# A change to a kernel

A Trainium2 kernel in raw Bass. Each change is traced through the code before it is run; then its result is given, and at the end why.

## The inputs

From the reference program:

~~~python
D_MODEL = 1024
BATCH = 1
SEQ = 512
DEPTH = 1
D_PLE = 256
HEAD_DIM = 64
ROPE_DIM = HEAD_DIM // 4
ROPE_THETA = 500000.0
N_HEADS_A = 8
N_HEADS_B = 8
WIDTH_A = N_HEADS_A * HEAD_DIM
WIDTH_B = N_HEADS_B * HEAD_DIM
N_IDX_HEADS = 8
IDX_DIM = 64
TOPK_MAX = 256
Q_BLOCK = 128
EPS = 1e-6
NEG = -1e30
SPLITS = (WIDTH_A, HEAD_DIM, HEAD_DIM, WIDTH_A,
          N_IDX_HEADS * IDX_DIM, IDX_DIM, N_IDX_HEADS,
          WIDTH_B, WIDTH_B, WIDTH_B, N_HEADS_B, WIDTH_B)
D_IN = sum(SPLITS)
DEPTH_2 = 2
GRID_W = 64
CTX_LEN = 256
D_MIX = D_MODEL
BRANCH_W = D_MIX // 2
A_HEADS = 8
A_QK = BRANCH_W // (2 * A_HEADS)
A_V = 2 * A_QK
CONV_W = 3
C_HEADS = 8
C_HEAD_DIM = BRANCH_W // C_HEADS
NA_KH = 8
NA_KW = 16
D_GROUPS = 8
D_GROUP_W = BRANCH_W // D_GROUPS
ROPE_BASE = 10000.0
N_EVEN = (DEPTH_2 + 1) // 2
N_ODD = DEPTH_2 // 2
EVEN_IN = 8 * BRANCH_W
ODD_IN = 6 * BRANCH_W
_drawn_inputs = setup_inputs
def setup_inputs(seed=0):
    out = dict(first_inputs(seed))
    for name, value in second_inputs(seed + 1).items():
        if name != "x":
            out[name + "_2"] = value
    return out
def setup_inputs(seed=0):
    import zlib
    import numpy as np
    out = dict(_drawn_inputs(seed))
    spreads = {}
    factors = {'g_post': 13.034,
     'g_ple': 17.108,
     'lam_a_2': 64.0,
     'subln_a_2': 34.301,
     'rpb_c_2': 38.17,
     'b_mod_2': 7.485,
     'norm_pre_2': 2.787,
     'norm_post_2': 3.896}
    for name, (base, spread) in spreads.items():
        noise = np.random.default_rng([zlib.crc32(name.encode()), seed]).standard_normal(out[name].shape)
        drawn = base * np.exp(spread * noise) if base else spread * noise
        out[name] = __import__('jax').numpy.asarray(drawn.astype(out[name].dtype))
    for name, factor in factors.items():
        out[name] = (out[name] * factor).astype(out[name].dtype)
    return out
~~~

## The kernel

This version passes the check below. Parts that the changes do not touch are left out, as marked.

~~~python
from contextlib import ExitStack
import numpy as np
import concourse.bass as bass
from concourse import mybir
F32 = mybir.dt.float32
F32R = mybir.dt.float32r
ALU = mybir.AluOpType
ACT = mybir.ActivationFunctionType
AX = mybir.AxisListType
P = 128
S = 512
L = 256
D = 1024
NK = D // P
ST = S // P
# ... lines 16 to 40 left out
NEAR_FROM = (0, 64, 192, 256)
# ... lines 42 to 47 left out
UNITS = {}
_n = 0
for _name, _k in STREAM:
    UNITS[_name] = list(range(_n, _n + _k))
    _n += _k
N_UNITS = _n
GRANULES = []
# ... lines 55 to 62 left out
N_GRANULES = len(GRANULES)
# ... lines 64 to 106 left out
def lay_out(a):
# ... lines 108 to 111 left out
    part = {n: w[:, o[j]:o[j + 1]] for j, n in enumerate(
        ("qa", "ka", "va", "ga", "qi", "ki", "wi", "qb", "kb", "vb", "fb", "gb"))}
# ... lines 114 to 133 left out
    stream = np.zeros((4 * N_GRANULES, P, 512), f)
# ... lines 135 to 144 left out
        stream[places] = chunks[f"mod{l}_{i}"].reshape(NK, P, 512)
    stream = np.ascontiguousarray(
# ... lines 147 to 165 left out
    for t, first in enumerate(NEAR_FROM):
        q, key = place[P * t:P * t + P, None], place[None, first:first + WINDOW]
# ... lines 168 to 181 left out
class Attention:
# ... lines 183 to 188 left out
    def next_preps(self, i):
        length = 4 if self.maps == 2 else 2 * self.tiles
        group, at = divmod(i, length)
        at -= 1 if self.maps == 2 else 2
        return (group + 1, at) if at in (0, 1) and (group + 1) * length < self.steps else None
def build(nc, dram, out):
    with ExitStack() as ctx:
# ... lines 196 to 200 left out
        XH, XL = (sb(n, [P, NK, S], F32R) for n in ("x_high", "x_low"))
        CH, CL = (sb(n, [P, NK, L], F32R) for n in ("ctx_high", "ctx_low"))
# ... lines 203 to 205 left out
        BH, BL = (sb(n, [P, 4, S], F32R) for n in ("b_high", "b_low"))
        B_BOTH = nc.alloc_sbuf_tensor_at("b_both", [P, 8 * S], dtype=F32R, offset=nc.sbuf_base - 4 * 8 * S)
        KH, KL = (sb(n, [P, 4, S + L], F32R) for n in ("k_high", "k_low"))
        QM = sb("q_masked", [P, 4, 2, S], F32R)
        WH, WL = (sb(n, [P, ROOM, 512], F32R) for n in ("w_high", "w_low"))
        RAW = sb("w_raw", [P, 2, 4, 512])
# ... lines 212 to 229 left out
        CHA, CLA = (t[:, :, :].rearrange("p (a two) n -> p a (two n)", two=2) for t in (CH, CL))
# ... lines 231 to 244 left out
        bank_full = [sem(f"bank_full{b}") for b in range(8)]
        bank_free = [sem(f"bank_free{b}") for b in range(8)]
        raw_in = [sem(f"raw_in{s}") for s in range(2)]
        w_hi, w_lo, w_used = sem("w_hi"), sem("w_lo"), sem("w_used")
        named = {}
        def sig(name):
            if name not in named:
                named[name] = sem(name)
            return named[name]
        def tile_in(t):
            return sig(f"x_in{t}" if t < ST else f"ctx_in{t - ST}")
        before, begun, tile_norm = {}, {}, {}
# ... lines 257 to 277 left out
        PLACE, before_in_place = {}, {}
# ... lines 279 to 288 left out
        fills, count, turn = {}, [0] * 8, {}
        unit_done = {}
        fed, ended = {"i": [], "ab": [], "n": [], "e": []}, {}
        closed, closed_at = [], {}
        def filled(eng, key):
            b, n = fills[key]
            eng.wait_ge(bank_full[b], n + 1)
# ... lines 296 to 299 left out
        def frees(ins, key):
            ins.then_inc(bank_free[fills[key][0]], 1)
# ... lines 302 to 318 left out
        PREPS = {}
# ... lines 320 to 329 left out
        def place_before(name, p):
            p, first = p - 4, PREPS["n"] if name == "n" else 0
# ... lines 332 to 437 left out
        N_G = arena(10240, 4, S)
        N_ROW = GROW[:, :, :].rearrange("p a n -> p (a n)")
        N_BROW, N_NROW = (MA[:, 2 * n:2 * n + 2, :].rearrange("p a n -> p (a n)") for n in range(2))
        N_O = arena(8192, ST, D)
# ... lines 442 to 447 stand in the diff
        def _(pe):
            def open_bank(key, b):
                fills[key] = (b, count[b])
                if count[b]:
                    pe.wait_ge(bank_free[b], count[b])
                if b in tied:
                    pe.wait_ge(*tied.pop(b))
                count[b] += 1
                return BANK[b]
            def open_two(key, b):
                open_bank(key, b)
                if count[b + 1]:
                    pe.wait_ge(bank_free[b + 1], count[b + 1])
                tied[b + 1] = (bank_free[b], count[b])
                return PS[:, 512 * b:512 * b + 1024]
# ... lines 463 to 466 left out
            def next_bank(key):
                n = turn[pool[0]] = turn.get(pool[0], -1) + 1
                return open_bank(key, pool[0][n % len(pool[0])])
            def fills_bank(mm, key):
                mm.then_inc(bank_full[fills[key][0]], 1)
            used, tied, unit_read = [0], {}, set()
            by_k = lambda hi, lo, n: [(hi[:, k, :], lo[:, k, :]) for k in range(n)]
            X, C, B, CA = (by_k(*p) for p in ((XH, XL, NK), (CH, CL, NK), (BH, BL, 4), (CHA, CLA, 4)))
# ... lines 475 to 477 left out
            def tiles(chunk, k, x, c=None, part="xc"):
                units, spec = UNITS[chunk], SPEC[chunk]
                u = units[k]
                pe.wait_ge(w_hi, u + 1)
                pe.wait_ge(w_lo, u + 1)
                wh, wl = PLACE[u]
                mine = [i for i, s in enumerate(spec) if s[0][-1] in part or ("x" in part and s[0][-1] != "c")]
                gives_back = part == "xc" or u in unit_read
                unit_read.add(u)
                for i in mine:
# ... lines 488 to 490 left out
                    first, last = kk == 0, kk == len(units) * len(spec) // n_tiles - 1
                    acc = next_bank(key) if first else BANK[fills[key][0]]
                    hi, lo = (c if kind.endswith("c") else x)[kk]
                    if kind == "fc":
                        one, two = slice(a, a + P), slice(a + P, b)
                        for n, (w, r) in enumerate(((wh, hi), (wh, lo), (wl, hi))):
                            pe.matmul(acc[:, 0:L], w[:, one], r, start=(first and n == 0), stop=False)
                        passes = ((wh[:, two], hi), (wh[:, two], lo), (wl[:, two], hi))
# ... lines 499 to 502 left out
                    else:
                        rows = slice(P * j, P * j + P)
# ... lines 505 to 510 left out
                    if last:
                        fills_bank(mm, key)
                        bk, n = fills[key]
                        if i == mine[-1] and gives_back:
                            unit_done[u] = (bank_full[bk], n + 1)
                    elif i == mine[-1] and gives_back:
                        used[0] += 1
                        mm.then_inc(w_used, 1)
                        unit_done[u] = (w_used, used[0])
                    yield
            def slim(chunk):
                units = UNITS[chunk]
                for part, x in enumerate((X, C)):
                    key = (chunk, part)
                    acc = open_bank(key, 6 + part)
                    for k in range(NK):
                        u = units[k // 4]
                        pe.wait_ge(w_hi, u + 1)
                        pe.wait_ge(w_lo, u + 1)
                        w = slice(P * (k % 4), P * (k % 4) + P)
                        wh, wl = (t[:, w] for t in PLACE[u])
                        hi, lo = x[k]
                        o = acc[:, 0:hi.shape[-1]]
                        for n, (l, r) in enumerate(((wh, hi), (wh, lo), (wl, hi))):
                            mm = pe.matmul(o, l, r, start=k == 0 and n == 0, stop=k == NK - 1 and n == 2)
                        if k == NK - 1:
                            fills_bank(mm, key)
                            closed.append(key)
                            if part:
                                unit_done[u] = (bank_full[fills[key][0]], fills[key][1] + 1)
                        elif part and k == 3:
                            used[0] += 1
                            mm.then_inc(w_used, 1)
                            unit_done[u] = (w_used, used[0])
# ... lines 545 to 548 left out
            def stream(*chunks):
                for chunk in chunks:
                    for k in range(len(UNITS[chunk])):
                        yield from tiles(chunk, k, X)
            def feed(phase, pieces, n):
                before = set(unit_done)
                for _ in range(n):
                    next(pieces, None)
                new = set(unit_done) - before
                fed[phase].append(max(new) if new else (fed[phase] or [-1])[-1])
                for chunk, units in UNITS.items():
                    if units[-1] in new:
                        ended[chunk] = (phase, len(fed[phase]) - 1)
                while closed:
# ... lines 563 to 569 stand in the diff
                    mm = pe.matmul(acc[32 * j:32 * j + 32, :], MX[:, 4 * half + j, :], RAW[:, g % 2, j, :],
                                   start=half == 0, stop=half == 1)
                if half:
                    fills_bank(mm, key)
                else:
                    mm.then_inc(sig("mod_half"), 1)
            def modulate_whole(layer, i, bank):
                key = (f"mod{layer}_{i}", 0)
# ... lines 578 to 584 stand in the diff
                    if not half:
                        mm.then_inc(sig("mod_half"), 1)
                fills_bank(mm, key)
            def turn_row(layer, i, acc):
# ... lines 589 to 592 left out
                fills_bank(mm, ("modT", layer, i))
            def turn_due():
                while due:
                    layer, i = due.pop()
                    turn_row(layer, i, next_bank(("modT", layer, i)))
            def gemm(chunk, x, c=None, ready=None, midway=None, part="xc"):
                n = len(UNITS[chunk])
                for k in range(n):
# ... lines 601 to 604 left out
                        modulate(*GUEST[chunk], int(k > 1))
                    if k == min(3, n - 2):
                        turn_due()
                    if k == 5 and midway:
# ... lines 609 to 642 stand in the diff
                    for t in range(tiles):
                        mm = pe.transpose(acc[:, P * t:P * t + P], src[t][:, P * k:P * k + P], ident)
                    fills_bank(mm, (name, k))
            def turn_pairs(name, src, pairs=range(NK // 2)):
                for p in pairs:
                    acc = next_bank((name, p))
# ... lines 649 to 652 left out
                    fills_bank(mm, (name, p))
            def score_pair(keys, banks, prep, t, kh, kl, more=()):
                pe.wait_ge(sig("qm"), prep + 1)
                qh, ql = (q[:, P * t:P * t + P] for q in query_place(prep))
                accs = [open_bank(key, bank)[:, 0:kh.shape[-1]] for key, bank in zip(keys, banks)]
                passes = [(qh, kh), (ql, kh), (qh, kl)]
                for n, (q, k) in enumerate(passes):
                    for hh, acc in enumerate(accs):
                        rows = half_of(hh)
                        mm = pe.matmul(acc, q[rows, :], k[rows, :], start=n == 0, stop=not more and n == 2)
                        if not more and n == 2:
                            fills_bank(mm, keys[hh])
                qm_last[prep] = keys[-1]
                return accs
            pe.wait_ge(sig("ident_in"), 16)
            accs = [next_bank(("xT", k)) for k in range(NK)]
            for t in range(ST):
                pe.wait_ge(sig("xn"), t + 1)
                for k in range(NK):
                    mm = pe.transpose(accs[k][:, P * t:P * t + P], A_X[:, t, P * k:P * k + P], ident)
                    if t == ST - 1:
                        fills_bank(mm, ("xT", k))
            gemm("keys", X, ready=turned("xT"))
            gemm("qi", X)
            unit("qa", 0, X)
            unit("qa", 1, X)
# ... lines 679 to 681 left out
            acc = next_bank(("vw", 0))
            for t in range(ST):
                mm = pe.transpose(acc[:, P * t:P * t + P], A_KF[:, 1, P * t:P * t + P], ident)
            fills_bank(mm, ("vw", 0))
            pool[0] = ALL
            for k in range(2, NK):
                unit("qa", k, X)
            pe.wait_ge(sig("ki_split"), 2)
            pool[0] = UPPER
            pieces, n_pieces = stream("qb", "kb"), 2 * 4 * NK
            for first in range(0, len(INDEX), 4):
                for i in (first, first + 2):
# ... lines 694 to 707 left out
            def score_both(s):
# ... lines 709 to 721 left out
                accs = score_pair(keys, (s % 3, (s + 1) % 3), prep_of(name, pr), t, kh, kl, more=name == "b")
                if name == "b":
                    for hh, acc in enumerate(accs):
                        rows, head = slice(64 * hh, 64 * hh + 40), 2 * pr + hh
                        pe.matmul(acc, HEAD_R[rows, head:head + 1].broadcast_to((40, P)), CT[rows, 0:w],
                                  start=False, stop=False)
                    for hh, acc in enumerate(accs):
                        fills_bank(pe.matmul(acc[:, P * t:w], IDENT_R, CAUSAL_R, start=False, stop=True), keys[hh])
            def turn_both(s):
# ... lines 731 to 733 left out
                acc = open_bank(key, 3 + s % 2)
                for kt in range(ATT[name].tile(i) + 1):
                    mm = pe.transpose(acc[:, P * kt:P * kt + P], A_P[:, i % 4, P * kt:P * kt + P], ident)
                fills_bank(mm, key)
            def values_both(n):
# ... lines 739 to 746 left out
                acc = open_bank(key, 5)
# ... lines 748 to 753 left out
                fills_bank(mm, key)
            pool[0] = LAST
            pieces = stream(*NARROW)
# ... lines 757 to 766 left out
            gemm("mb0", X)
            gemm("mb1", X)
# ... lines 769 to 771 left out
            def turn_input(k):
                if k == 3:
                    pe.wait_ge(sig("p_in"), 16 * ST)
                    turns("pT", ST, M_PIN, range(2))
# ... lines 776 to 782 stand in the diff
                def ready(k):
                    if k in (1, 2):
                        pool[0] = turning
                        turns(name, ST, src, range(2 * k + 2, 2 * k + 4))
                        pool[0] = summing
                    done(k)
# ... lines 789 to 793 left out
            gemm("pg0", X, ready=behind("x1T", rows_of(M_X), (4, 5), pool[0], turned("x1T")))
# ... lines 795 to 803 left out
            by_tiles("pg1", X, last_pair)
            def gate_rows(layer, parts=(4, 5)):
                for i in parts:
                    consumed(pe, (f"mod{layer}_{i}", 0))
                    for v in range(2 - layer):
                        key = ("modG", layer, i, v)
                        acc = next_bank(key)
                        fills_bank(pe.matmul(acc[:, :], SEL[:, 2 + P * v:2 + P * v + P], gate_row(layer, i),
                                             start=True, stop=True), key)
            pe.wait_ge(sig("cT_lo"), NK // 2)
            pool[0] = (5, 7)
            for k in range(NK):
                unit("e_q", k, X, C, "c")
            pool[0] = (4, 6)
            for k in range(4):
                unit("e_k", k, X, C, "c")
# ... lines 820 to 823 left out
            for k in range(4, NK):
                unit("e_k", k, X, C, "c")
            pool[0] = (5, 7, 1, 2)
            gemm("e_q", X, C, ready=behind("x2T", G_XN, (3, 0), pool[0], split("x2T_lo")), part="x")
            pool[0] = (3, 0, 4, 6)
            gemm("e_k", X, C, part="x")
            for k in range(NK):
                pool[0] = (5, 7, 1, 2, 4, 6)
                unit("e_v", k, X, C)
            pool[0] = ALL
            def score_even(s):
                x, pr, t, hh = EVEN[s]
                w, head, c = keys_of(s), 2 * pr + hh, P * t if x else S + P * t
                for kind in "kq":
# ... lines 838 to 844 stand in the diff
                        mm = pe.matmul(acc[:, c0:c1], q, k[:, c0:c1], start=True, stop=True)
                    fills_bank(mm, key)
            def turn_even(s, c):
                pe.wait_ge(sig("e_p"), s + 1)
                key = ("e", "T", s, c)
                acc = open_bank(key, 4)
                for kt in range(c, min(keys_of(s) // P, c + 4)):
                    mm = pe.transpose(acc[:, P * (kt - c):P * (kt - c) + P], map_place(s, 0)[:, P * kt:P * kt + P], ident)
                fills_bank(mm, key)
            def values_even(d):
# ... lines 855 to 862 left out
                acc = open_bank(key, 5)
# ... lines 864 to 868 left out
                fills_bank(mm, key)
            pieces, n = (piece for chunk in SLIM for piece in slim(chunk)), len(EVEN)
            for s in range(n):
# ... lines 872 to 882 left out
                if s in TURN_AFTER:
                    turn_row(*TURN_AFTER[s], open_bank(("modT", *TURN_AFTER[s]), 5))
            pool[0] = APART_E
            turn_even(n - 3, 0)
            unit("gc", 0, X, C)
            turn_even(n - 3, 4)
            unit("gc", 1, X, C)
            turn_even(n - 2, 0)
            values_even(n // 2 - 2)
            unit("gc", 2, X, C)
            turn_even(n - 2, 4)
            unit("gc", 3, X, C)
            turn_even(n - 1, 0)
            unit("gc", 4, X, C)
            turn_even(n - 1, 4)
            for k in range(5, NK):
                unit("gc", k, X, C)
                if k == 5:
                    values_even(n // 2 - 1)
                if k >= 5:
                    for i in range(2 * (k - 5), 2 * (k - 5) + 2):
                        pe.wait_ge(sig("sq"), i + 1)
                        key = ("ms", SIX[i])
                        acc = open_bank(key, 4 + i % 2)
                        fills_bank(pe.matmul(acc[:, :], square("ones_blk"), E_SQ[:, SIX[i], :], start=True, stop=True), key)
            pool[0] = GATED
            for _ in zip(tiles("e_ga", 0, X, C), tiles("e_ga", 1, X, C)):
# ... lines 910 to 913 left out
            for k in range(2, NK):
                unit("e_ga", k, X, C)
                if k == 4:
                    pool[0] = MEANS
                    gate_rows(0, (5,))
                    pool[0] = GATED
            mixed = [(BH[:, k, :], BL[:, k, :]) for k in range(4)] + X[:4]
            mixed_c = [(KH[:, k, 0:L], KL[:, k, 0:L]) for k in range(4)] + C[:4]
# ... lines 922 to 928 stand in the diff
            pool[0] = (5, 4)
            for k in range(4):
                unit("eo1", k, mixed, mixed_c, "c")
            pe.wait_ge(sig("x3n"), ST)
# ... lines 933 to 935 left out
            for k in range(4, NK):
                unit("eo1", k, mixed, mixed_c, "c")
# ... lines 938 to 943 left out
            gemm("n_q", X, ready=behind("x3T", G_X3N, (2, 6), pool[0], split("x3T_lo")), midway=turn_context)
            pe.wait_ge(sig("c3T_lo"), NK // 2)
            pool[0] = (5, 4, 2, 6, 3, 7, 0)
            gemm("n_k", X, C)
            pool[0] = (1, 5, 4, 2, 6, 3)
            gemm("n_v", X, C)
# ... lines 950 to 952 left out
            def score_near(d):
# ... lines 954 to 956 left out
                accs = [open_bank(key, 2 * (d % 2) + hh) for hh, key in enumerate(keys)]
                qh, ql = (q[:, P * t:P * t + P] for q in query_place(prep_of("n", pr)))
                first = NEAR_FROM[t]
                parts = ((slice(0, WINDOW), slice(first, first + WINDOW)), (slice(WINDOW, WINDOW + L), slice(S, S + L)))
                for out, of in parts:
                    kh, kl = KH[:, pr, of], KL[:, pr, of]
                    for n, (q, k) in enumerate(((qh, kh), (ql, kh), (qh, kl))):
                        for hh, acc in enumerate(accs):
                            rows = half_of(hh)
                            mm = pe.matmul(acc[:, out], q[rows, :], k[rows, :], start=n == 0, stop=n == 2)
                            if out.start and n == 2:
                                fills_bank(mm, keys[hh])
# ... lines 969 to 972 left out
            def turn_near(s):
                pe.wait_ge(sig("n_p"), s + 1)
                key, p = ("n", "T", s), N_P[s % 4]
                acc = open_bank(key, 4)
                for n in range(4):
                    mm = pe.transpose(acc[:, P * n:P * n + P], p[:, P * n:P * n + P], ident)
                fills_bank(mm, key)
            def values_near(d):
# ... lines 981 to 989 left out
                acc = open_bank(key, 5)
                for n, v in enumerate(near_values(t)):
# ... lines 992 to 995 left out
                fills_bank(mm, key)
            pool[0] = LAST
            steps = ATT["n"].steps
            pieces, n_pieces, n_feeds = stream("gn0", "gn1", "gd0", "gd1"), 4 * 4 * 4, steps + 2
# ... lines 1000 to 1009 left out
            gemm("ud", X)
            gate_rows(1)
            gemm("dft", B, ready=turned("ud"))
            for j in range(4):
                consumed(pe, ("dft", j))
                acc = next_bank(("fmix", j))
                pe.matmul(acc[:, 0:HALF + 1], square("dft_c"), N_F[:, j, 0:HALF + 1], start=True, stop=True)
                fills_bank(pe.matmul(acc[:, HALF + 1:S], square("dft_s"), N_F[:, j, HALF + 1:S], start=True, stop=True),
# ... lines 1018 to 1034 stand in the diff
        def _(pool):
# ... lines 1036 to 1043 stand in the diff
            def low_query(name, pr):
                p = prep_of(name, pr)
                high, out = query_place(p)
                pool.wait_ge(sig("qm_hi"), p + 1)
# ... lines 1048 to 1054 left out
            for s in range(len(BOTH)):
                if s % 8 == 2 and s // 8 < 7:
                    group = s // 8 + 1
                    low_query("ab"[group // 4], group % 4)
# ... lines 1059 to 1082 left out
        columns_of = lambda rows, t: rows.rearrange("(r c) n -> c r n", c=COLUMNS)[16 * t:16 * t + 16]
        @block.sync
        def _(sp):
            for t in range(ST):
                sp.dma_start(A_X[:, t, :], dram["x"][P * t:P * t + P, :]).then_inc(sig(f"x_in{t}"), 16)
            def stacked(kind, head):
# ... lines 1089 to 1091 left out
                for m in range(2):
                    for n, part in enumerate(parts):
# ... lines 1094 to 1099 left out
            def stacks(step):
                if step < 0:
                    consumed(sp, ("e_k", 4))
                    sp.wait_ge(sig("ke_lo"), 1)
                    sp.wait_ge(sig("q_low"), 1)
# ... lines 1105 to 1108 left out
                if step == 1:
                    consumed(sp, ("e_k", 5))
                    sp.wait_ge(sig("ke_lo"), 4)
                    sp.wait_ge(sig("q_low"), 4)
# ... lines 1113 to 1117 left out
                if step == PAIR_STEPS + 1:
# ... lines 1119 to 1121 left out
                    for hh in range(2):
                        sp.wait_ge(sig(f"k_stacked{hh}"), 96 * 3)
                    stacked("q", 5)
                if step == 2 * PAIR_STEPS - 1:
                    for hh in range(2):
                        sp.wait_ge(sig(f"q_stacked{hh}"), 96 * 3)
# ... lines 1128 to 1130 left out
            def swap(chunk, src, out):
                for at in (0, 64):
                    for a, b in ((0, 8), (8, 0)):
                        sp.dma_start(out[at + a:at + a + 8], src[at + b:at + b + 8]).then_inc(sig(f"{chunk}_swapped"), 16)
            STACK_STEPS = (-1, 1, PAIR_STEPS - 2, PAIR_STEPS + 1, 2 * PAIR_STEPS - 1)
            made = 0
            def split_in(u):
                if u <= UNITS["ub_0"][-1]:
                    return 0
                return min([f // 2 + 1 for f, last in enumerate(fed["e"]) if last + ROOM >= u], default=len(EVEN))
# ... lines 1141 to 1144 left out
            for g in range(N_GRANULES):
# ... lines 1146 to 1149 left out
                if g == 2:
                    sp.dma_start(SQC[:, 1:, :], dram["squares"][1:].rearrange("a p n -> p a n")).then_inc(sig("consts_in"), 16)
                    sp.dma_start(SEL[:, :], dram["sel"]).then_inc(sig("consts_in"), 16)
                    sp.dma_start(LAM[:, :], dram["lam"].broadcast_to((P, P))).then_inc(sig("consts_in"), 16)
                    sp.dma_start(TAB[:, :, :], dram["tables"][0:2].rearrange("a p n -> p a n")).then_inc(sig("tab_a_in"), 16)
                if g == granule_of(UNITS["qi"][0]) + 2:
                    sp.wait_ge(sig("swap_clear"), 1)
                    consumed(sp, ("keys", 0))
                    swap("keys", A_KF[:, 0, :], K_SWAPPED)
                if g == granule_of(UNITS["qa"][0]) + 2:
                    sp.wait_ge(sig("ct_hi"), 2)
                    sp.wait_ge(sig("ct_lo"), 2)
                    for j in range(4):
                        consumed(sp, ("qi", j))
                    swap("qi", A_QI, A_SWAPPED)
                if g == granule_of(UNITS["qb"][0]) + 2:
                    sp.wait_ge(sig("rope_a_out"), 5)
                    for j in range(4):
                        consumed(sp, ("qa", j))
                    swap("qa", A_QA, A_SWAPPED)
                if g >= 2 and GRANULES[g - 2][0] == "w":
                    done = 4 * (GRANULES[g - 2][1] + 1)
                    sp.wait_ge(w_hi, done)
                    sp.wait_ge(w_lo, done)
                elif g >= 2:
                    _, mod, half = GRANULES[g - 2]
                    if half:
# ... lines 1177 to 1182 stand in the diff
                for c in range(2 if t < ST - 1 else 1):
                    part = slice(512 * c, 512 * c + 512)
                    sp.wait_ge(sig("x4"), 2 * t + c + 1)
                    sp.dma_start(columns_of(out, t)[:, :, part], N_O[:, t, part]).then_inc(sig("stored"), 16)
        scr = lambda c, n=1: SM[:, c:c + n]
        @block.scalar
        def _(act):
            at = [0]
            def high(upto):
# ... lines 1192 to 1199 stand in the diff
                    at[0] += 1
            def ahead(chunk):
                high(UNITS[chunk][-1] + ROOM - 1)
            def link(ins):
# ... lines 1204 to 1207 left out
            def rms(name, n, src, ready, junk, c=SSQ, each=False):
                squares_summed, b = stage("squares_summed", name, n)
                for t in range(n):
# ... lines 1211 to 1214 left out
                    if each:
                        root_made, r = stage("root_made", name, n)
                        act.wait_ge(squares_summed, b + t + 1)
                        act.activation(scr(c + t), scr(c + t), ACT.Sqrt, bias=col("eps"), scale=1.0 / D)\
# ... lines 1219 to 1223 left out
                act.activation(scr(c, n), scr(c, n), ACT.Sqrt, bias=col("eps"), scale=1.0 / D)\
                   .then_inc(root_made, 1)
            def norm_tile(name, t, src, c):
# ... lines 1227 to 1229 left out
                act.activation(scr(c + t), scr(c + t), ACT.Sqrt, bias=col("eps"), scale=1.0 / D)\
# ... lines 1231 to 1258 left out
            act.dma_start(COLS[:, :], dram["cols"]).then_inc(sig("cols_in"), 16)
            act.dma_start(ident, dram["squares"][0]).then_inc(sig("ident_in"), 16)
# ... lines 1261 to 1293 left out
            for c, q, scale in (("qi", A_QI, 1.0), ("qa", A_QA, -0.125)):
# ... lines 1295 to 1301 left out
                if c == "qi":
                    high(UNITS["qa"][5])
                    act.wait_ge(sig("rope_a_out"), 1)
                    for i, own in KEY_HALVES:
                        for rows in (own, half_of(1) if own == half_of(0) else half_of(0)):
                            act.copy(BH[rows, i, :], A_KF[own, 0, :]).then_inc(sig("ki_hi"), 1)
# ... lines 1308 to 1385 left out
            for s in range(len(BOTH) + 8):
# ... lines 1387 to 1397 left out
                if s % 8 == 1 and s // 8 < 7:
                    group = s // 8 + 1
                    (prep_a if group < 4 else prep_b)(group % 4)
            for t in range(ST):
                act.dma_start(M_PIN[t], dram["p"][P * t:P * t + P, :]).then_inc(sig("p_in"), 16)
# ... lines 1403 to 1439 left out
            high(UNITS["wo1"][3])
            act.wait_ge(sig("mrg_lo"), 8)
            for t in range(ST):
                act.dma_start(M_X[:, t, :], dram["x"][P * t:P * t + P, :]).then_inc(sig(f"x_in{t}"), 16)
            for r, v in enumerate((M_GPOST, M_GPLE)):
                act.dma_start(v, dram["rows"][r:r + 1, :].broadcast_to((P, D))).then_inc(sig("norm_rows_in"), 16)
            high(UNITS["wo1"][6])
# ... lines 1447 to 1449 left out
            high(UNITS["wo1"][-1])
            for t in range(ST):
                consumed(act, ("wo0", t))
                consumed(act, ("wo1", t))
# ... lines 1454 to 1456 left out
            for c in range(2):
                if c:
                    act.wait_ge(sig("x1"), ST)
                    for t in range(LT):
                        act.dma_start(G_CX[:, t, :], dram["ctx"][P * t:P * t + P, :]).then_inc(sig(f"ctx_in{t}"), 16)
# ... lines 1462 to 1465 left out
            for k in range(NK):
# ... lines 1467 to 1471 left out
            def affine_pairs(name):
                for p in range(NK // 2):
# ... lines 1474 to 1487 left out
            high(UNITS["pg1"][-1])
            affine_pairs("cT")
            for t in range(ST):
# ... lines 1491 to 1496 stand in the diff
                act.wait_ge(sig("ge"), 5 + t)
                norm_tile("e", t, M_E[t], 4)
            high(UNITS["e_k"][5])
# ... lines 1500 to 1504 left out
            def affine_split(name, halfway):
                for k in range(NK):
# ... lines 1507 to 1510 left out
            for t in range(ST):
                act.dma_start(dram["x2"][P * t:P * t + P, :], M_X[:, t, :]).then_inc(sig("x2_out"), 16)
            act.dma_start(TAB[:, :, :], dram["tables"][2:4].rearrange("a p n -> p a n")).then_inc(sig("tab_e_in"), 16)
# ... lines 1514 to 1539 left out
            def exps_even(s, m):
# ... lines 1541 to 1546 left out
                b = fills[key][0]
# ... lines 1548 to 1601 left out
            act.dma_start(E_BROW, dram["rows"][4:5, :].broadcast_to((P, D))).then_inc(sig("gate_rows0_in"), 16)
            act.dma_start(E_NROW, dram["rows"][2:3, :].broadcast_to((P, D))).then_inc(sig("gate_rows0_in"), 16)
# ... lines 1604 to 1648 left out
            def x3_ready(t):
                act.wait_ge(sig("x3"), t + 1)
                act.dma_start(dram["x3"][P * t:P * t + P, :], E_O[:, t, :]).then_inc(sig("x3_out"), 16)
# ... lines 1652 to 1677 left out
            for h in range(2):
                act.dma_start(PAIR_BIAS(h), dram["bias"][h]).then_inc(sig(f"bias_in{h}"), 16)
# ... lines 1680 to 1684 left out
            for i in range(6):
                ps = filled(act, ("n_k", i))
                p = 2 * (i - 4)
                hi, k = (KH[:, i, 0:S], ps) if i < 4 else (KH[:, p:p + 2, S:S + L], pair(ps))
                act.copy(hi, k).then_inc(sig("nk_hi"), 1)
# ... lines 1690 to 1698 left out
            def exps_n(i, t):
# ... lines 1700 to 1704 left out
                if t == ST - 1 and i // (2 * ST) + 1 < HEADS // 2:
                    h = 2 * (i // (2 * ST)) + hh
                    act.dma_start(PAIR_BIAS(h), dram["bias"][h + 2]).then_inc(sig(f"bias_in{hh}"), 16)
# ... lines 1708 to 1758 left out
            act.dma_start(N_BROW, dram["rows"][5:6, :].broadcast_to((P, D))).then_inc(sig("gate_rows1_in"), 16)
            act.dma_start(N_NROW, dram["rows"][3:4, :].broadcast_to((P, D))).then_inc(sig("gate_rows1_in"), 16)
# ... lines 1761 to 1778 left out
            for t in range(3):
                act.dma_start(N_X[:, t, :], columns_of(dram["x3"], t)).then_inc(sig(f"x_in{t}"), 16)
            act.dma_start(N_QT[:, 0:2, :].rearrange("p a n -> p (a n)"), columns_of(dram["x3"], 3)).then_inc(sig("x_in3"), 16)
            high(UNITS["oo1"][-1])
# ... lines 1783 to 1787 left out
            act.activation(scr(95), scr(95), ACT.Sqrt)
            for t in range(ST):
                ps = filled(act, ("oo1", t))
                act.activation(M_JUNK[:, 0:512], ps[:, :], ACT.Square, accum_out=scr(8 + t)).then_inc(sig("out_squared"), 1)
                act.wait_ge(sig("out_squared"), ST + t + 1)
                act.activation(scr(8 + t), scr(8 + t), ACT.Sqrt, bias=scr(SSQ + t), scale=1.0 / D).then_inc(sig("out_root"), 1)
            act.wait_ge(sig("x4"), 2 * ST)
            act.dma_start(columns_of(out, ST - 1)[:, :, 512:], N_O[:, ST - 1, 512:]).then_inc(sig("stored"), 16)
            act.wait_ge(sig("stored"), 2 * 16 * ST)
        @block.vector
        def _(dve):
            dve_step = [0]
            def link(ins):
                dve_step[0] += 1
                ins.then_inc(sig("dve_step"), 1)
                dve.wait_ge(sig("dve_step"), dve_step[0])
# ... lines 1804 to 1832 left out
            def low(out, x, hi, hi_name, n):
                dve.wait_ge(sig(hi_name), n)
                return dve.tensor_tensor(out, x, hi.bitcast(F32), ALU.subtract)
# ... lines 1836 to 1844 left out
            for k in range(NK):
# ... lines 1846 to 1857 left out
            dve.tensor_reduce(scr(80, 2), lam4[:, :, 0, :], AX.X, ALU.add).then_inc(sig("lam_dot"), 1)
# ... lines 1859 to 2042 left out
            for c, name, q, g, hi, lo in (("ga", "oa", A_QA, GA, BH, BL), ("gb", "ob", A_QB, GB, CHA, CLA)):
# ... lines 2044 to 2048 left out
                for j in range(4):
                    dve.wait_ge(sig(f"{name}_g"), j + 1)
                    low(lo[:, j, :], q[:, j, :], hi[:, j, :], f"{name}_hi", j + 1).then_inc(sig(f"{name}_lo"), 1)
# ... lines 2052 to 2074 left out
                frees(dve.tensor_copy(M_O[:, t, 512:1024], ps[:, :]), ("wo1", t))
# ... lines 2076 to 2373 left out
INPUTS = ("stream", "x", "ctx", "p", "cols", "rows", "squares", "tables", "sel", "lam", "bias")
def kernel(**inputs):
# ... lines 2376 to 2379 left out
    dram = {n: nc.dram_tensor(n, arrays[n].shape, F32, kind="ExternalInput").ap() for n in INPUTS}
    for n in ("x2", "x3"):
        dram[n] = nc.dram_tensor(n + "_kept", (S, D), F32, kind="Internal").ap()
# ... lines 2383 to 2386 left out
~~~

## The check

Each version is built for the chip and then run in the instruction-level simulator with its race detector on. The run must end, and the outputs must be finite and agree with the reference within bounds. A version can fail by a data race, a semaphore race, a deadlock, NaN or inf, wrong values, a read of memory that it has not written, or a refusal by the build. The simulator fills memory that was never written with NaN and refuses most reads of bytes that still belong to an earlier tile. The race detector takes semaphore waits and drains, with what follows from them, as order. Queue order serves between TensorE's matmuls and transposes, except in the row-tile case below; on another engine it does not order a compute instruction's write after an earlier compute instruction's read, whatever the distance. It also counts as data races, when nothing orders them, two engines on one PSUM bank and 32-partition quadrant, reads included; two matmuls from different row tiles of one tiling mode into one bank and quadrant; and two Pool instructions in which different Q7 cores both read or both write the same 16 partitions, the cores being counted from each operand's start partition. A wait on an engine's compute instruction covers its earlier compute instructions. Most reads of SBUF or PSUM bytes last written under another tensor's name are refused, padding included.

## Change 1, to the kernel above

~~~diff
--- before.py
+++ after.py
@@ -442,6 +442,7 @@
         N_X = arena(3072, 3, D)
         gate_row = lambda layer, i: (MROW if layer else GROW)[:, i % 2, :]
         PAIR_BIAS = lambda h: N_B[:, 4 * (h % 2):4 * (h % 2) + 4, :].rearrange("p t n -> p (t n)")
+        landed = lambda g, part=3: 16 * (part + 1) if g == 0 else 16 * (g // 2 + (1 if g % 2 else 4))
         qm_last = {}
         IDENT_R, CAUSAL_R, HEAD_R = MASKR[:, 0:P], MASKR[:, P:2 * P], MASKR[:, 2 * P:]
         @block.tensor
@@ -563,7 +564,7 @@
                     closed_at[closed.pop(0)] = (phase, len(fed[phase]) - 1)
             def modulate(layer, i, half):
                 g = GRANULE["m", (layer, i), half]
-                pe.wait_ge(raw_in[g % 2], 16 * (g // 2 + 1))
+                pe.wait_ge(raw_in[g % 2], landed(g))
                 key = (f"mod{layer}_{i}", 0)
                 acc = BANK[fills[key][0]] if half else next_bank(key)
                 for j in range(4):
@@ -578,7 +579,7 @@
                 acc = open_bank(key, bank)
                 for half in range(2):
                     g = GRANULE["m", (layer, i), half]
-                    pe.wait_ge(raw_in[g % 2], 16 * (g // 2 + 1))
+                    pe.wait_ge(raw_in[g % 2], landed(g))
                     for j in range(4):
                         mm = pe.matmul(acc[32 * j:32 * j + 32, :], MX[:, 4 * half + j, :], RAW[:, g % 2, j, :],
                                        start=half == 0, stop=half == 1)
@@ -609,34 +610,36 @@
                         midway()
                 if chunk in GUEST and GUEST[chunk][1] < 4:
                     due.append(GUEST[chunk])
-            def by_tiles(chunk, x, after=None, gives_back=True):
+            def by_tiles(chunk, x, after=None, gives_back=True, together=1):
                 units = UNITS[chunk]
-                for t in range(ST):
-                    rows = slice(P * t, P * t + P)
-                    acc = next_bank((chunk, t))
-                    ks = [*range(4, NK), *range(4)] if t == ST - 1 else range(NK)
+                for first in [0, *range(together, ST)]:
+                    group = range(together) if first == 0 else (first,)
+                    accs = {t: next_bank((chunk, t)) for t in group}
+                    ks = [*range(4, NK), *range(4)] if ST - 1 in group else range(NK)
                     for k in ks:
                         u = units[k]
-                        if t == 0:
+                        if first == 0:
                             pe.wait_ge(w_hi, u + 1)
                             pe.wait_ge(w_lo, u + 1)
                             unit_read.add(u)
                         (hi, lo), (wh, wl) = x[k], PLACE[u]
-                        for n, (l, w) in enumerate(((hi, wh), (hi, wl), (lo, wh))):
-                            mm = pe.matmul(acc[:, :], l[:, rows], w, start=k == ks[0] and n == 0,
-                                           stop=k == ks[-1] and n == 2)
-                        if k == ks[-1]:
-                            fills_bank(mm, (chunk, t))
-                            bk, n = fills[chunk, t]
-                            done = (bank_full[bk], n + 1)
-                        elif t == ST - 1 and gives_back:
-                            used[0] += 1
-                            mm.then_inc(w_used, 1)
-                            done = (w_used, used[0])
-                        if t == ST - 1 and gives_back:
-                            unit_done[u] = done
+                        for t in group:
+                            rows = slice(P * t, P * t + P)
+                            for n, (l, w) in enumerate(((hi, wh), (hi, wl), (lo, wh))):
+                                mm = pe.matmul(accs[t][:, :], l[:, rows], w, start=k == ks[0] and n == 0,
+                                               stop=k == ks[-1] and n == 2)
+                            if k == ks[-1]:
+                                fills_bank(mm, (chunk, t))
+                                bk, n = fills[chunk, t]
+                                done = (bank_full[bk], n + 1)
+                            elif t == ST - 1 and gives_back:
+                                used[0] += 1
+                                mm.then_inc(w_used, 1)
+                                done = (w_used, used[0])
+                            if t == ST - 1 and gives_back:
+                                unit_done[u] = done
                     if after:
-                        after(t)
+                        after(first)
             def turns(name, tiles, src, ks):
                 for k in ks:
                     acc = next_bank((name, k))
@@ -776,7 +779,7 @@
                     turn[ALL] -= 2
             gemm("bb1", CA, ready=turn_input)
             gemm("wo0", X, ready=split("mrg_lo"))
-            by_tiles("wo1", X)
+            by_tiles("wo1", X, together=2)
             gemm("ple0", B, ready=turned("pT"))
             gemm("ple1", B)
             def behind(name, src, turning, summing, done):
@@ -838,7 +841,7 @@
                     pe.wait_ge(sig(f"{kind}_stacked{hh}"), 96 * (pr + 1))
                 for m in range(2):
                     key = ("e", "S", s, m)
-                    acc = (open_two if x else open_bank)(key, 2 * m)
+                    acc = open_two(key, 2 * m) if x else open_bank(key, 2 * m + s % 2)
                     q, k = stack("q", head, m)[0:96, c:c + P], stack("k", head, m)[0:96]
                     for c0 in range(0, w, 512):
                         c1 = min(c0 + 512, w)
@@ -922,7 +925,7 @@
             pool[0] = (3, 7, 4, 5, 6)
             gemm("eo0", mixed, mixed_c, ready=lambda k: pe.wait_ge(sig("mix_lo"), 3 * (k // 2) + 3), part="x")
             pool[0] = (0, 1, 2, 6, 4)
-            by_tiles("eo1", mixed, lambda t: turn_due(), gives_back=False)
+            by_tiles("eo1", mixed, lambda t: turn_due(), gives_back=False, together=2)
             pool[0] = (3, 7)
             for k in range(NK):
                 unit("eo0", k, mixed, mixed_c, "c")
@@ -1018,17 +1021,7 @@
                            ("fmix", j))
             mixed = [(KH[:, k, 0:S], KL[:, k, 0:S]) for k in range(4)] + X[4:]
             gemm("oo0", mixed, ready=split("nix_lo"))
-            for t in range(ST):
-                rows = slice(P * t, P * t + P)
-                acc = next_bank(("oo1", t))
-                for k, u in enumerate(UNITS["oo1"]):
-                    if t == 0:
-                        pe.wait_ge(w_hi, u + 1)
-                        pe.wait_ge(w_lo, u + 1)
-                    (hi, lo), (wh, wl) = mixed[k], PLACE[u]
-                    for n, (l, w) in enumerate(((hi, wh), (hi, wl), (lo, wh))):
-                        mm = pe.matmul(acc[:, :], l[:, rows], w, start=k == 0 and n == 0, stop=k == NK - 1 and n == 2)
-                fills_bank(mm, ("oo1", t))
+            by_tiles("oo1", mixed, gives_back=False, together=2)
         SSQ, NEGMAX, ROWSUM, RINV, TOP8 = 0, 16, 24, 32, 40
         QUERIES = {"a": A_QA, "b": A_QB, "n": N_QT}
         @block.gpsimd
@@ -1036,8 +1029,8 @@
             def low_weights(first, last):
                 for u in range(first, last + 1):
                     g = granule_of(u)
-                    if u % 4 == 0:
-                        pool.wait_ge(raw_in[g % 2], 16 * (g // 2 + 1))
+                    if u % 4 == 0 or g == 0:
+                        pool.wait_ge(raw_in[g % 2], landed(g, u % 4))
                     pool.wait_ge(w_hi, u + 1)
                     pool.tensor_tensor(PLACE[u][1], RAW[:, g % 2, u % 4, :],
                                        PLACE[u][0].bitcast(F32), ALU.subtract).then_inc(w_lo, 1)
@@ -1177,6 +1170,10 @@
                         filled(sp, ("mod%d_%d" % mod, 0))
                     else:
                         sp.wait_ge(sig("mod_half"), MODS.index(mod) + 1)
+                if g == 0:
+                    for n in range(4):
+                        sp.dma_start(RAW[:, 0, n, :], dram["stream"][0][:, 512 * n:512 * n + 512]).then_inc(raw_in[0], 16)
+                    continue
                 sp.dma_start(RAW[:, g % 2, :, :].rearrange("p a n -> p (a n)"),
                              dram["stream"][g]).then_inc(raw_in[g % 2], 16)
             for t in range(ST):
@@ -1192,8 +1189,8 @@
                 while at[0] <= min(upto, N_UNITS - 1):
                     u = at[0]
                     g = granule_of(u)
-                    if u % 4 == 0:
-                        act.wait_ge(raw_in[g % 2], 16 * (g // 2 + 1))
+                    if u % 4 == 0 or g == 0:
+                        act.wait_ge(raw_in[g % 2], landed(g, u % 4))
                     if before_in_place[u] is not None:
                         act.wait_ge(*unit_done[before_in_place[u]])
                     act.copy(PLACE[u][0], RAW[:, g % 2, u % 4, :]).then_inc(w_hi, 1)
@@ -1491,6 +1488,7 @@
                 if t == 3:
                     high(UNITS["e_k"][0])
                 gate_out(4 + t)
+                act.activation(scr(95), scr(95), ACT.Sqrt)
                 if t:
                     x2_squared(t - 1)
                 high(UNITS["e_q"][min(3 * t + 1, 7)] if t < 3 else UNITS["e_k"][3])
~~~

### Trace

1. The hunks in order.
 - `landed(g, part)` gives wait values for `raw_in[g % 2]`.
 - `modulate` and `modulate_whole` use it.
 - `by_tiles` gains `together`, opening several accumulators at once. It touches `fills`, `turn`, `w_used` and `unit_done`.
 - `wo1` and `eo1` use `together=2`.
 - `score_even` puts context scores in bank `2*m + s%2`, so banks 0 to 3.
 - The `oo1` loop becomes a `by_tiles` call.
 - Pool `low_weights` and Activation `high` wait per unit when g is 0.
 - SP loads granule 0 as four DMAs, all incrementing `raw_in[0]`.
 - Activation gains a `Sqrt` on `scr(95)` in the x2 loop.

2. Totals of `landed`. Granule 0 adds 4 x 16 = 64. Granule 2 adds 16, giving 80, and `16 * (1 + 4)` is 80. Granule 4 gives 96 = 16 * (2 + 4). Odd granules 1 and 3 give 16 and 32, as before. The default `part=3` at g = 0 gives 64. The totals agree, and every printed wait on `raw_in` was changed with them.

3. Addresses of granule 0. `RAW[:, 0, n, :]` is [128, 512] and `dram["stream"][0][:, 512 * n:512 * n + 512]` has the same shape, since the old copy filled four 512-column pieces from that row. The `continue` skips only the ordinary DMA. The bytes are right.

4. Intermediate waits of granule 0. SP issues the pieces n = 0, 1, 2, 3 back to back, each with `.then_inc(raw_in[0], 16)` and nothing between them. Activation, for u = 0, does `act.wait_ge(raw_in[g % 2], landed(g, u % 4))` = 16 and then `act.copy(PLACE[0][0], RAW[:, 0, 0, :])`. For u = 1 it waits for 32, for u = 2 for 48, and for u = 3 for 64. Does 16 mean piece 0 has landed?
 Each piece is a 128-partition transfer, so it runs on 16 SDMA engines, each posting +1 after its own data. The Trainium skill's DMA page says completion is not FIFO per issuing engine. It says that when two DMAs in flight share a semaphore, early engine completions of the later one can fill the count while the earlier is incomplete. Fifteen increments from piece 0 and one from piece 1 reach 16 with one engine's eight partitions of piece 0 still missing.
 No other wait precedes the copy in `high` except `before_in_place[u]`, which concerns the destination. So the waits for 16, 32 and 48 can be met by different increments; only the wait for 64 is unambiguous.

5. Does Pool inherit it? It waits for `landed(0, u % 4)` and then `w_hi >= u + 1`. The latter follows Activation's copy, which rests on the same ambiguous count. Nothing there repairs it. The old code had one DMA in flight on each slot's semaphore: granule 2 is issued only after `sp.wait_ge(w_hi, done)` and `w_lo` with done = 4. Those waits still keep granule 2 from overlapping granule 0, because units 0 to 3 must all have been read, unit 3 after 64.

6. `by_tiles` with `together=2`. `[0, *range(2, 4)]` is 0, 2, 3, with groups (0, 1), (2,), (3,). For k = 0 the three passes into `accs[0]` start with `start=True`, then the same into `accs[1]`, in different banks, so the open groups do not clear each other's bits. At k = 7 each closes with `stop=True` and fills its own bank. Tile 3 takes ks 4..7, 0..3; start is at k = 4 and stop at k = 3. Units are given back only there, so no weight is released while tile 0, 1 or 2 needs it. With `together=1` the list is 0, 1, 2, 3 and `last_pair` gets the same arguments.

7. `eo1` now calls `turn_due()` after 0, 2 and 3. Keys are opened as tile 0, tile 1, then `modT`, each on its own entry of (0, 1, 2, 6, 4). Readers find banks through `fills`. The consumer order for `modT` is in omitted lines; delaying it behind tile 1 makes tile 1 wait for no `modT` consumer, so no printed cycle appears.

8. `oo1`: `gives_back=False` avoids `w_used`, which matches the removed loop. Its `w_hi` and `w_lo` waits reappear under `first == 0`, and all eight units are covered in the first group.

9. `score_even`. Could bank 1 be overwritten while a two-bank score is still being read? `open_two(key, 0)` stores `tied[1] = (bank_free[0], count[0])`. A later `open_bank(key, 1)` pops it and waits. A two-bank open after a context use waits for `bank_free[b + 1]`. The neighbours use banks 4, 5, 6 and 7. This place closes on the `b in tied` lines.

10. The added `Sqrt` reads and writes `scr(95)`. The first writer of that column is not printed; the existing late `Sqrt` on it suggests an earlier initialisation but does not prove it. Between repeats stand `norm_tile` and `x2_squared`, whose own waits are partly omitted. This stays a small open risk.

11. Weighing. The one defect shown entirely in printed lines is step 4: four unordered DMAs share `raw_in[0]` and are waited on at 16, 32 and 48. It comes at the start of the stream, before anything in steps 6 to 10. The forecast is a report of a semaphore race on `raw_in[0]`; the same fault seen from the memory side would be a data race on `RAW`. Values may well be right in the simulator's timing, but the detector should object first.

Verdict before the run: it fails with a semaphore race (chance of passing: 17 in 100).

### Result

The version failed with a semaphore race.

~~~text
SemaphoreRace: Pool (I-9014) waits for semaphore $116 raw_in0 >= 16, which can be met by SP (I-9820) (incremented it to 16) and also by SP (I-9823) (incremented it to 64): on hardware the wait may pass after either.
~~~

## Trying a fix

Step 4 of the trace found this fault. In the message, Pool I-9014 waits for `raw_in0` >= 16, and SP I-9820 (to 16) or I-9823 (to 64) can meet it. No semaphore is spare, so each piece's increment must be ordered after the one before it.

~~~diff
--- before.py
+++ after.py
@@ -1173,4 +1173,6 @@
                 if g == 0:
                     for n in range(4):
+                        if n:
+                            sp.wait_ge(raw_in[0], 16 * n)
                         sp.dma_start(RAW[:, 0, n, :], dram["stream"][0][:, 512 * n:512 * n + 512]).then_inc(raw_in[0], 16)
                     continue
~~~

SP now issues piece n only once `raw_in[0]` holds 16 * n. The waits for 16, 32 and 48 on Activation and Pool then have only later increments left over, each ordered after those they count. All totals in `landed` stay, no semaphore is added, and SP waits only for its own DMAs, so no cycle arises. The price is that the pieces no longer overlap. A second fault in the bank changes or the added `Sqrt` may still be hidden. Chance of passing: 83 in 100.

The patched version passed the check.

The run confirms that ordered increments satisfy the detector; the patched version was not run on a chip. The fault is cured with more order than needed: the pieces lose their overlap, and granule 1 is issued only after piece 2 has landed. "No semaphore is spare" is shown by no printed line, and "must be ordered" is too strong: a semaphore per piece in flight would also order the waits. No other printed place needs mending.

## Why change 1 failed

An increment that a wait for at least a count did not count is safe if it is ordered after the wait or after the increments that the wait counted. The base had one DMA per slot in flight: the next waited for `w_hi` and `w_lo` of granule g - 2, or for the matmuls that read it. A chip could be harmed: the Trainium skill's DMA page reports stale partitions on trn2 in one such program.

The trace in hindsight. The forecast was right. Steps 4 and 5 decided it and hold; step 5 carried the fault to Pool, the engine that the message names. Recounted: `landed` gives 64, 80 and 96 for granules 0, 2 and 4, and 16 and 32 for granules 1 and 3; `done` is 4 for granule 0.

Steps 7 and 10 rested on left-out lines (the `modT` readers, the first writer of `scr(95)`). The patched version keeps the grouped `by_tiles`, the bank change in `score_even` and the added `Sqrt`, and it passed as a whole, so those doubts are settled for the simulator only. Step 11's data race on `RAW` was not reported.

To carry over. When several DMAs share a semaphore, as when one is split so that a reader can start early, check for each wait that every increment it does not count is ordered after the wait or after the increments it counts; issue order on SP's queue does not make 16 mean that the first piece landed.
